# A change to a kernel

A Trainium2 kernel in Tile for eight cores. Each change is traced through the code before it is run; then its result is given, and at the end why.

## The inputs

From the reference program:

~~~python
D_MODEL = 2048
BATCH = 1
SEQ = 512
DEPTH = 1
MIX_WIDTH = D_MODEL
DIFF_WIDTH = MIX_WIDTH // 2
MLA_WIDTH = MIX_WIDTH - DIFF_WIDTH
DH_DIFF = 64
DV_DIFF = 2 * DH_DIFF
H_DIFF = DIFF_WIDTH // DV_DIFF
QK_NOPE = 128
QK_ROPE = 64
QK_HEAD = QK_NOPE + QK_ROPE
V_MLA = 128
H_MLA = MLA_WIDTH // V_MLA
Q_LORA = 512
KV_LORA = 256
ROPE_THETA = 10000.0
D_FF = ((8 * D_MODEL + 3 * 256 - 1) // (3 * 256)) * 256
REL_BUCKETS = 32
REL_MAX_DIST = 128
Q_BLOCK = 128
EPS = 1e-6
Q_DIFF_COLS = H_DIFF * 2 * DH_DIFF
K_DIFF_COLS = H_DIFF * 2 * DH_DIFF
V_DIFF_COLS = H_DIFF * DV_DIFF
IN_COLS = Q_DIFF_COLS + K_DIFF_COLS + V_DIFF_COLS + Q_LORA + KV_LORA + QK_ROPE
kernel_name = "hybrid_diffattn_mla_adaln_encoder"
_drawn_inputs = setup_float32
def setup_float32(seed: int = 0) -> dict:
    key = jax.random.key(0)
    ks = jax.random.split(key, 24)
    f32 = jnp.float32
    L = DEPTH
    def w(k, shape, fan_in, scale=1.0):
        return jax.random.normal(k, shape, f32) * (scale * fan_in ** -0.5)
    def gain(k, shape):
        return 1.0 + 0.02 * jax.random.normal(k, shape, f32)
    return {
        "x": jax.random.normal(ks[0], (BATCH, SEQ, D_MODEL), f32),
        "c": jax.random.normal(ks[1], (BATCH, D_MODEL), f32),
        "rel_bias": 0.5 * jax.random.normal(ks[2], (REL_BUCKETS, H_DIFF), f32),
        "w_ada": w(ks[3], (L, D_MODEL, 6 * D_MODEL), D_MODEL, 0.5),
        "b_ada": 0.1 * jax.random.normal(ks[4], (L, 6 * D_MODEL), f32),
        "g_norm1": gain(ks[5], (L, D_MODEL)),
        "w_in": w(ks[6], (L, D_MODEL, IN_COLS), D_MODEL),
        "g_q_diff": gain(ks[7], (L, DH_DIFF)),
        "g_k_diff": gain(ks[8], (L, DH_DIFF)),
        "lambda_vecs": 0.1 * jax.random.normal(ks[9], (L, 4, DH_DIFF), f32),
        "g_subln": gain(ks[10], (L, DV_DIFF)),
        "g_q_a": gain(ks[11], (L, Q_LORA)),
        "w_q_b": w(ks[12], (L, Q_LORA, H_MLA * QK_HEAD), Q_LORA),
        "g_kv_a": gain(ks[13], (L, KV_LORA)),
        "w_kv_b": w(ks[14], (L, KV_LORA, H_MLA * (QK_NOPE + V_MLA)), KV_LORA),
        "g_q_mla": gain(ks[15], (L, QK_HEAD)),
        "g_k_mla": gain(ks[16], (L, QK_HEAD)),
        "w_out": w(ks[17], (L, MIX_WIDTH, D_MODEL), MIX_WIDTH),
        "g_norm2": gain(ks[18], (L, D_MODEL)),
        "w_gate": w(ks[19], (L, D_MODEL, D_FF), D_MODEL),
        "w_up": w(ks[20], (L, D_MODEL, D_FF), D_MODEL),
        "w_down": w(ks[21], (L, D_FF, D_MODEL), D_FF),
    }
def setup_float32(seed=0):
    import zlib
    import numpy as np
    out = dict(_drawn_inputs(seed))
    spreads = {}
    factors = {'rel_bias': 3.503,
     'g_norm1': 8.0,
     'g_q_diff': 8.0,
     'g_k_diff': 8.0,
     'lambda_vecs': 8.0,
     'g_subln': 24.239,
     'g_q_a': 8.0,
     'w_q_b': 3.462,
     'g_kv_a': 8.0,
     'g_q_mla': 8.0,
     'g_k_mla': 8.0,
     'g_norm2': 8.0}
    for name, (base, spread) in spreads.items():
        noise = np.random.default_rng([zlib.crc32(name.encode()), seed]).standard_normal(out[name].shape)
        drawn = base * np.exp(spread * noise) if base else spread * noise
        out[name] = __import__('jax').numpy.asarray(drawn.astype(out[name].dtype))
    for name, factor in factors.items():
        out[name] = (out[name] * factor).astype(out[name].dtype)
    return out
def setup_inputs():
    return {k: jnp.asarray(v).astype(jnp.bfloat16) for k, v in setup_float32(0).items()}
~~~

## The kernel

This version passes the check below. Parts that the changes do not touch are left out, as marked.

~~~python
import math
import numpy as np
import ml_dtypes
from concourse import mybir
import concourse.bass as bass
from concourse.expressions import smin
AF = mybir.ActivationFunctionType
ALU = mybir.AluOpType
AX = mybir.AxisListType
BF = mybir.dt.bfloat16
F32 = mybir.dt.float32
FH = mybir.dt.float16
G = [list(range(8))]
EPS = 1e-6
S, D, FF = 512, 2048, 5632
# ... lines 16 to 31 left out
def _consts():
    bf = ml_dtypes.bfloat16
    p = np.arange(128)
    ident = np.eye(128)
    blk = (p[:, None] // 64 == p[None, :] // 64).astype(np.float64)
    ones = np.ones((128, 128))
    perm = np.zeros((128, 128))
# ... lines 39 to 50 left out
    cs = np.concatenate([c, c, -s, s], axis=0).astype(np.float32)
    return cb, onehot.astype(bf), cs
def kernel(tc, ins, outs):
# ... lines 54 to 57 left out
    d_oh = nc.inline_tensor(oh_np, name="k_oh")
    d_cs = nc.inline_tensor(cs_np, name="k_cs")
    d_f = nc.dram_tensor("k_f", [1, 1024], BF)
    KB = 1024
    from contextlib import ExitStack
    es = ExitStack()
# ... lines 64 to 66 left out
    def B(shape, dt, off, name):
        return big.tile(shape, dt, name=name, offset=off)
    def P(shape, dt, name):
        return per.tile(shape, dt, name=name)
    def PS(shape, name, dt=F32):
        return psum.tile(shape, dt, name=name, tag="b")
    lat_g = B([128, 8, 512], FH, 0, "lat_g")
    at_gd = B([128, 8, 512], BF, 8 * KB, "at_gd")
    at_gm = B([128, 8, 512], BF, 16 * KB, "at_gm")
    A0 = 80 * KB
    x_sb = B([128, 4, 2048], BF, A0, "x_sb")
    hT = B([128, 16, 512], FH, A0 + 16 * KB, "hT")
    wl = B([128, 16, 128], BF, A0 + 32 * KB, "wl")
    wq = B([128, 16, 128], BF, A0 + 36 * KB, "wq")
    wk = B([128, 16, 128], BF, A0 + 40 * KB, "wk")
    wv = B([128, 16, 128], BF, A0 + 44 * KB, "wv")
    ada_off = [A0 + 48 * KB, A0 + 56 * KB, A0 + 64 * KB, 72 * KB]
    cb = P([128, 768], BF, "cb")
    ident, blk, ones, perm, dup, flip = [cb[:, i * 128:(i + 1) * 128] for i in range(6)]
    cs = P([128, 512], F32, "cs")
# ... lines 87 to 89 left out
    colA = P([128, 32], F32, "colA")
    colB = P([128, 13], F32, "colB")
    AB = P([128, 2], F32, "AB")
    Ag = P([128, 8, 2], F32, "Ag")
    B1g = P([128, 8, 2], FH, "B1g")
    B2 = P([128, 2], F32, "B2")
    B2g = P([128, 8, 2], F32, "B2g")
    A2 = P([128, 2], F32, "A2")
    gt1 = P([128, 2], F32, "gt1")
    gt2 = P([128, 2], F32, "gt2")
    xTs = P([128, 2, 512], BF, "xTs")
# ... lines 101 to 103 left out
    nlam = P([128, 1], F32, "nlam")
    mega = es.enter_context(ExitStack())
    att = mega.enter_context(tc.sbuf_pool(name="att", bufs=1))
    def T(shape, dt, name, tag=None, bufs=None):
        return att.tile(shape, dt, name=name, tag=tag or name, bufs=bufs)
    rot = {}
    def RT(shape, dt, name, base, size, n):
        c = rot.get(name, 0)
        rot[name] = c + 1
        return B(shape, dt, base + size * (c % n), f"{name}_{c}")
    dma_hist = []
    def paced(out_, in_, depth=3):
        d = nc.sync.dma_start(out=out_, in_=in_)
        if len(dma_hist) >= depth:
            tc.add_manual_dep(d.ins, dma_hist[-depth].ins.name, SYNC, reason="pace")
        dma_hist.append(d)
    def load(out_, in_):
        nc.sync.dma_start(out=out_, in_=in_)
    smalls = []
    ET = mybir.EngineType
    order = es.enter_context(ExitStack())
    order.enter_context(tc.manual_schedule(engines={ET.SP}))
    CE = {ET.PE, ET.Activation, ET.DVE}
    front = ExitStack()
    front.enter_context(tc.manual_schedule(engines=CE))
# ... lines 129 to 132 left out
    load(rowsA[0:16, :], ins["c"][0].rearrange("(a b) -> a b", b=128))
    load(x_sb[:, 0, :], ins["x"][0, 0:128, :])
    load(cb[:], d_cb[:, :])
    for t in range(1, 4):
        dma_hist.append(nc.sync.dma_start(out=x_sb[:, t, :], in_=ins["x"][0, t * 128:(t + 1) * 128, :]))
    pid = nc.sync.partition_id()
    mod0 = ins["w_ada"][0]
    win = ins["w_in"][0]
    loff = smin(pid * 128, 704)
    ada = {}
    def load_ada(m, slot, parts=4):
        tl = B([128, 16, 256], BF, ada_off[slot], f"ada{m}")
        ada[m] = tl
        n = 16 // parts
        for h in range(parts):
            if smalls:
                load(*smalls.pop(0))
            paced(tl[:, h * n:(h + 1) * n, :],
                  mod0[h * n * 128:(h + 1) * n * 128, bass.ds(pid * 256 + m * 2048, 256)].rearrange("(t p) c -> p t c", p=128))
    def load_win(tl, base, hs=(0, 4, 8, 12)):
        for h in hs:
            if smalls:
                load(*smalls.pop(0))
            paced(tl[:, h:h + 4, :], win[h * 128:(h + 4) * 128, bass.ds(base, 128)].rearrange("(t p) c -> p t c", p=128))
    wqb = T([128, 4, 192], FH, "wqb")
    wqs = T([128, 4, 128], FH, "wqs")
    wkv = T([128, 2, 256], FH, "wkv")
    oh = B([32, 1024], BF, A0 + 72 * KB, "oh")
    relb = T([32, 1], BF, "relb")
    lam_in = T([128, 256], BF, "lam_in")
    xsl = T([128, 4, 256], BF, "xsl")
    bview = ins["b_ada"].rearrange("o (m c) -> (o m) c", m=6)
    for j in range(2):
        load(rowsA[16 + 6 * j:22 + 6 * j, :], bview[:, bass.ds(pid * 256 + j * 128, 128)])
# ... lines 167 to 174 stand in the diff
    small(rowsB[4:6, :], ins["g_kv_a"].rearrange("o (a b) -> (o a) b", b=128))
    row = lambda n, a, b, r, off=0: small(rowsB[r:r + 1, off:off + b - a], ins[n][:, a:b])
    for base, nm in ((6, "g_q_mla"), (8, "g_k_mla")):
        row(nm, 0, 128, base)
        row(nm, 128, 192, base + 1, 64)
# ... lines 180 to 187 stand in the diff
    def rsqrt(dst, src, scale, post=0.0, eps=EPS):
        nc.scalar.activation(dst, src, AF.Ln, scale=scale, bias=eps)
        nc.scalar.activation(dst, dst, AF.Exp, scale=-0.5, bias=post)
    ss = T([128, 4], F32, "ss")
    rs = T([128, 4], F32, "rs")
    def sumsq(eng, t, c0, c1, dst):
        jk = B([128, c1 - c0], BF, 24 * KB + 4 * KB * t + 2 * c0, f"junk{t}_{c0}")
        src = x_sb[:, t, c0:c1]
        if eng == 0:
            nc.scalar.activation(jk[:], src, AF.Square, accum_out=dst)
        else:
            nc.vector.tensor_tensor_reduce(out=jk[:], in0=src, in1=src, scale=1.0, scalar=0.0,
                                           op0=ALU.mult, op1=ALU.add, accum_out=dst)
    cact = T([16, 128], FH, "cact")
    cT = P([128, 16], FH, "cT")
    ce = T([16, 128], F32, "ce")
    nc.scalar.activation(ce[:], rowsA[0:16, :], AF.Exp, scale=-1.0)
    nc.vector.tensor_scalar(out=ce[:], in0=ce[:], scalar1=1.0, scalar2=None, op0=ALU.add)
    nc.vector.reciprocal(ce[:], ce[:])
    nc.vector.tensor_tensor(out=cact[:], in0=rowsA[0:16, :], in1=ce[:], op=ALU.mult)
    nc.vector.tensor_copy(identH[:], ident)
    nc.vector.tensor_copy(identF[:], ident)
    pc = PS([128, 16], "pc", FH)
# ... lines 211 to 214 left out
    def trans(t):
        for h in range(2):
            pt = PS([128, 8, 128], f"pt{t}{h}", BF)
            pts[t, h] = pt
            for k in range(8):
                kk = h * 8 + k
                nc.tensor.transpose(pt[:, k, :], x_sb[:, t, kk * 128:(kk + 1) * 128], ident)
# ... lines 222 to 238 left out
    rsqrt(rs[:], ss[:], 1.0 / D, eps=epsb[:])
    pa = PS([128, 32], "pa", BF)
    nc.tensor.transpose(pa[:], rowsA[:], ident[0:32, 0:32])
    nc.vector.tensor_copy(colA[:], pa[:])
    bcol = lambda m: colA[:, 16 + m:28:6]
    mv_hook, anchor = [], []
    def matvec(m):
        pm = PS([128, 2], f"pm{m}")
        for j in range(2):
            for k in range(16):
                i_ = nc.tensor.matmul(pm[:, j:j + 1], ada[m][:, k, j * 128:(j + 1) * 128], cT[:, k:k + 1], start=k == 0, stop=k == 15)
                if mv_hook:
                    mv_hook[0](i_)
        return pm
    def modcol(m, dst):
        nc.vector.tensor_tensor(out=dst, in0=matvec(m)[:], in1=bcol(m), op=ALU.add)
    b1g = T([128, 2], F32, "b1g")
    def modscale(m, g, dst):
        nc.vector.scalar_tensor_tensor(out=b1g[:], in0=bcol(m), scalar=1.0, in1=g, op0=ALU.add, op1=ALU.mult)
        pm = matvec(m)
        nc.vector.tensor_tensor(out=dst, in0=pm[:], in1=g, op=ALU.mult)
        nc.vector.tensor_tensor(out=dst, in0=dst, in1=b1g[:], op=ALU.add)
    modscale(1, colA[:, 28:30], AB[:, 0:2])
    pwm = PS([128, 512], "pwm")
# ... lines 263 to 283 stand in the diff
    xA = P([128, 2, 512], F32, "xA")
    gA = P([128, 2], F32, "gA")
    wmh = []
    def fw(f, k):
        if f == 10:
            return wmh[0][:, k, :]
        i = f // 2
        if i < 2:
            return wgu[f % 2, 0][:, k, i * 128:(i + 1) * 128]
        return wgu[f % 2, 1][:, k, (i - 2) * 128:(i - 1) * 128]
    def ffn_bias(f0, f1):
        pbf = PS([128, f1 - f0], f"pbf{f0}")
        for f in range(f0, f1):
            for k in range(16):
                i_ = nc.tensor.matmul(pbf[:, f - f0:f - f0 + 1], fw(f, k), b2b[:, k // 2, k % 2:k % 2 + 1], start=k == 0, stop=k == 15)
                if mv_hook:
                    mv_hook[0](i_)
        nc.vector.tensor_copy(biasg[:, f0:f1], pbf[:])
    wgu = {}
    rg = dict(replica_groups=G)
    with tc.collective(shared_outs=[Ag[:], B1g[:], lat_g[:], at_gd[:], at_gm[:], B2g[:]], sems=6, **rg) as cc:
        def gather(sem, dst, src, pat="R p f -> S p R f"):
            n = cc.remote_dma_broadcast_einops(dst, src, remote_sem=cc.sems[sem], repeat=pat)
            cc.wait_inc(cc.sems[sem], n, acquire=[dst])
        gather(0, Ag[:], AB[:, 0:2])
        prs_ = PS([128, 512], "prs")
        def rs_row(t):
            dr = T([128, 128], FH, "dr", bufs=4)
# ... lines 312 to 321 stand in the diff
                nc.tensor.matmul(p[:], w[:, k, :], hT[:, k, :], start=k == 0, stop=k == 15)
        pl = PS([128, 512], "pl")
        proj(wl, pl, 0, 16)
        for t in range(4):
# ... lines 326 to 335 stand in the diff
            return t_
        def bias(w, i):
            pb_ = PS([128, 1], f"pb{i}")
            for k in range(16):
# ... lines 340 to 380 stand in the diff
        nc.vector.tensor_tensor(out=gqk[:], in0=colB[:, 10:11], in1=colB[:, 11:12], op=ALU.mult)
# ... lines 382 to 410 stand in the diff
        wo = B([128, 16, 256], BF, 72 * KB, "wo")
        for h in range(0, 16, 4):
            paced(wo[:, h:h + 4, :], ins["w_out"][0, h * 128:(h + 4) * 128, :].rearrange("(t p) c -> p t c", p=128))
        for b, (c0, c1) in enumerate(((0, 256), (256, 704))):
            for n, nm in enumerate(("w_gate", "w_up")):
                w_ = B([128, 16, c1 - c0], BF, ([24, 40][b] + n * (c1 - c0) // 32) * KB, f"w{n}{b}")
                wgu[n, b] = w_
# ... lines 418 to 459 stand in the diff
            def pv_():
# ... lines 461 to 543 stand in the diff
            sl = slice(i * 128, (i + 1) * 128)
            nc.tensor.matmul(pss[:, 0, i:i + 1], sqn[:, sl], o1, start=True, stop=False)
            nc.tensor.matmul(pss[:, 0, i:i + 1], sqp[:, sl], ones[0:64, 0:1], start=False, stop=True)
            for k in range(4):
# ... lines 548 to 640 stand in the diff
        pgb = PS([128, 256], "pgb")
        for j in range(2):
            nc.vector.tensor_scalar(out=dgf[j][:], in0=identF[:], scalar1=gt2[:, j:j + 1], scalar2=None, op0=ALU.mult)
            nc.tensor.matmul(pgb[:, j * 128:(j + 1) * 128], onesF[:], dgf[j][:], start=True, stop=True)
        nc.scalar.copy(gbc[:], pgb[:])
    mega.close()
    wdp = es.enter_context(tc.sbuf_pool(name="wdp", bufs=1, reuse_waits="tile"))
    wd = wdp.tile([128, 8, 5, 256], BF, name="wd")
    wdm = wdp.tile([128, 8, 256], BF, name="wdm")
    act_g = [B([128, 8, 512], BF, A0 + 8 * KB * j, f"act_g{j}") for j in range(5)]
    actm_g = B([128, 8, 256], BF, A0 + 40 * KB, "actm_g")
    u_g = [B([128, 8, 512], BF, A0 + 44 * KB + 8 * KB * j, f"u_g{j}") for j in range(2)]
    out_g = [B([128, 8, 256], BF, A0 + 60 * KB + 4 * KB * j, f"out_g{j}") for j in range(4)]
# ... lines 654 to 656 left out
    def F(shape, dt, name, tag=None, bufs=None):
        o, n, b = FO[tag or name]
        return RT(shape, dt, tag or name, int(o * KB), int(n * KB), b)
    with tc.collective(shared_outs=[t[:] for t in act_g + [actm_g] + u_g + out_g + [st_g]], sems=13, **rg) as cc:
        def gather(sem, dst, src, pat="R p f -> S p R f"):
            n = cc.remote_dma_broadcast_einops(dst, src, remote_sem=cc.sems[sem], repeat=pat)
            cc.wait_inc(cc.sems[sem], n, acquire=[dst])
        pst = PS([1, 512], "pstat")
        for j in range(2):
            u = F([128, 512], BF, "u", bufs=2)
            nc.vector.scalar_tensor_tensor(out=u[:], in0=pw[j][:], scalar=gA[:, j:j + 1], in1=xA[:, j, :], op0=ALU.mult, op1=ALU.add)
            gather(j, u_g[j][:], u[:])
            nc.vector.scalar_tensor_tensor(out=x1T[:, j, :], in0=pw[j][:], scalar=gt1[:, j:j + 1], in1=xTs[:, j, :],
                                           op0=ALU.mult, op1=ALU.add)
            sq = F([128, 512], BF, "sq1", bufs=2)
            nc.scalar.activation(sq[:], x1T[:, j, :], AF.Square)
            nc.tensor.matmul(pst[:], ones[:, 0:1], sq[:], start=j == 0, stop=j == 1)
        st = F([1, 512], BF, "st")
        trig = nc.vector.tensor_copy(st[:], pst[:])
        wm = B([128, 16, 128], BF, 68 * KB, "wm")
        wmh.append(wm)
        nc.vector.tensor_copy(wm[:, :, 0:64], wgu[0, 1][:, :, 384:448])
        nc.vector.tensor_copy(wm[:, :, 64:128], wgu[1, 1][:, :, 384:448])
        n0 = len(dma_hist)
        load_ada(5, 3)
        wdr = ins["w_down"][0].rearrange("(r f) c -> r f c", r=8)
        for r in range(8):
            paced(wd[:, r, :, :], wdr[r, 0:640, :].rearrange("(j p) c -> p j c", p=128))
        for h in range(2):
            paced(wdm[h * 64:(h + 1) * 64, :, :], wdr[:, 640:704, :].rearrange("r p c -> p r c"))
# ... lines 687 to 693 stand in the diff
            for j in range(2):
                nc.tensor.transpose(px[:, j * 128:(j + 1) * 128], x1T[:, j, t * 128:(t + 1) * 128], identF[:])
            nc.scalar.copy(xr[:, t, :], px[:])
        R2 = F([128, 512], F32, "R2")
        def make_r2():
            p = PS([128, 512], "pr2")
            nc.tensor.matmul(p[:], ones[0:8, :], st_g[:], start=True, stop=True)
            rsqrt(R2[:], p[:], 1.0 / D, eps=epsb[:])
# ... lines 702 to 706 left out
        def evac(pg, pu, i):
            gt = F([128, 512], F32, "gt", bufs=2)
            sl_ = F([128, 512], F32, "sil", bufs=2)
            ut = F([128, 512], F32, "ut", bufs=2)
            nc.vector.tensor_tensor(out=gt[:], in0=pg[:], in1=R2[:], op=ALU.mult)
            nc.scalar.activation(sl_[:], gt[:], AF.Silu, bias=biasg[:, 2 * i:2 * i + 1])
            nc.vector.tensor_tensor(out=ut[:], in0=pu[:], in1=R2[:], op=ALU.mult)
            nc.vector.scalar_tensor_tensor(out=actl[i][:], in0=ut[:], scalar=biasg[:, 2 * i + 1:2 * i + 2], in1=sl_[:],
                                           op0=ALU.add, op1=ALU.mult)
            gather(3 + i, act_g[i][:], actl[i][:])
        pf_ = {}
        for f in range(4):
            pf_[f] = PS([128, 512], f"pf{f}")
# ... lines 720 to 726 left out
        for i in range(2, 5):
            ps_ = [PS([128, 512], f"pf{2 * i}"), PS([128, 512], f"pf{2 * i + 1}")]
# ... lines 729 to 737 left out
        gt = F([128, 512], F32, "gt", bufs=2)
        sl_ = F([128, 512], F32, "sil", bufs=2)
        nc.vector.tensor_tensor(out=gt[:], in0=pmx[:], in1=R2[:], op=ALU.mult)
        nc.scalar.activation(sl_[64:128, :], gt[0:64, :], AF.Silu, bias=biasg[0:64, 10:11])
        for h in range(2):
            hs = slice(h * 256, (h + 1) * 256)
            nc.vector.scalar_tensor_tensor(out=actm[h * 64:(h + 1) * 64, :], in0=gt[64:128, hs], scalar=biasg[64:128, 10:11],
                                           in1=sl_[64:128, hs], op0=ALU.add, op1=ALU.mult)
        gather(8, actm_g[:], actm[:])
# ... lines 747 to 757 left out
        down(0, range(4))
        down(1, range(4))
        for t in range(4):
            p = pd[t]
            down(t, (4, 5) if t < 2 else range(6))
            o1_ = F([128, 256], F32, "o1", bufs=2)
            ob = F([128, 256], BF, "ob", bufs=2)
            nc.vector.tensor_tensor(out=o1_[:], in0=p[:], in1=gbc[:], op=ALU.mult)
# ... lines 766 to 771 stand in the diff
~~~

## The check

Each version is built for the chip and then run in the instruction-level simulator with its race detector on. The run must end, and the outputs must be finite and agree with the reference within bounds. A version can fail by a data race, a semaphore race, a deadlock, NaN or inf, wrong values, a read of memory that it has not written, or a refusal by the build. The simulator fills memory that was never written with NaN and refuses most reads of bytes that still belong to an earlier tile. Tile gives a tile its slot at its first write; tiles of one tag take their slots in the order in which the code first writes them, while other ready work may be reordered; a deadlock over slots is found when the kernel is built. The race detector takes semaphore waits and drains, with what follows from them, as order. Queue order serves between TensorE's matmuls and transposes, except in the row-tile case below; on another engine it does not order a compute instruction's write after an earlier compute instruction's read, whatever the distance. It also counts as data races, when nothing orders them, two engines on one PSUM bank and 32-partition quadrant, reads included; two matmuls from different row tiles of one tiling mode into one bank and quadrant; and two Pool instructions in which different Q7 cores both read or both write the same 16 partitions, the cores being counted from each operand's start partition. A wait on an engine's compute instruction covers its earlier compute instructions. Most reads of SBUF or PSUM bytes last written under another tensor's name are refused, padding included.

## Change 1, to the kernel above

~~~diff
--- before.py
+++ after.py
@@ -167,8 +167,6 @@
     load(rowsA[28:30, :], ins["g_norm1"].rearrange("o (a b) -> (o a) b", b=128))
     load(rowsA[30:32, :], ins["g_norm2"].rearrange("o (a b) -> (o a) b", b=128))
     load_ada(1, 0)
-    load(oh[:], d_oh[:, :])
-    load(relb[:], ins["rel_bias"][:, :])
     def small(out_, in_):
         smalls.append((out_, in_))
     small(rowsB[0:4, :], ins["g_q_a"].rearrange("o (a b) -> (o a) b", b=128))
@@ -180,8 +178,10 @@
     row("g_q_diff", 0, 64, 10, 64)
     row("g_k_diff", 0, 64, 11, 64)
     row("g_subln", 0, 128, 12)
+    small(oh[:], d_oh[:, :])
+    small(relb[:], ins["rel_bias"][:, :])
+    load_ada(0, 1)
     load_win(wl, loff + 3072)
-    load_ada(0, 1)
     epsb = P([128, 1], F32, "epsb")
     nc.vector.memset(epsb[:], EPS)
     nc.gpsimd.memset(onesF[:], 1.0)
@@ -263,21 +263,16 @@
     for _ in range(6):
         nc.tensor.matmul(pwm[:], ident, cb[:, 0:512], start=True, stop=True)
     frow = B([1, 1024], BF, A0 + 74 * KB, "frow")
-    for h in range(2):
-        pf = PS([1, 512], f"pf{h}")
-        nc.tensor.matmul(pf[:], relb[:], oh[:, h * 512:(h + 1) * 512], start=True, stop=True)
-        nc.scalar.copy(frow[:, h * 512:(h + 1) * 512], pf[:])
+    tfl = T([128, 896], BF, "tfl")
+    load_win(wk, pid * 128 + 1024)
     smalls.append((d_f[:, :], frow[:]))
-    load_win(wk, pid * 128 + 1024)
-    tfl = T([128, 896], BF, "tfl")
-    load_win(wq, pid * 128, (0, 4))
-    smalls.append((tfl[:], bass.AP(d_f, 0, [[1, 128], [1, 896]])))
-    load_win(wq, pid * 128, (8, 12))
+    smalls.append((lam_in[:], ins["lambda_vecs"].rearrange("o a b -> o (a b)").to_broadcast([128, 256])))
+    load_win(wq, pid * 128)
+    load(tfl[:], bass.AP(d_f, 0, [[1, 128], [1, 896]]))
+    paced(wkv[:].bitcast(BF), ins["w_kv_b"][0].rearrange("(t p) c -> p t c", p=128))
     paced(wqb[:].bitcast(BF), ins["w_q_b"][0].rearrange("(t p) c -> p t c", p=128))
-    paced(wkv[:].bitcast(BF), ins["w_kv_b"][0].rearrange("(t p) c -> p t c", p=128))
     paced(cs[:], d_cs[:, :])
     load_win(wv, pid * 128 + 2048)
-    load(lam_in[:], ins["lambda_vecs"].rearrange("o a b -> o (a b)").to_broadcast([128, 256]))
     paced(xsl[:], ins["x"][0, :, bass.ds(pid * 256, 256)].rearrange("(t p) c -> p t c", p=128))
     load_ada(4, 2)
     b2b = P([128, 8, 2], FH, "b2b")
@@ -312,10 +307,15 @@
             nc.vector.tensor_scalar(out=dr[:], in0=ident, scalar1=rs[:, t:t + 1], scalar2=None, op0=ALU.mult)
             drs.append(dr)
         drs = []
+        B1 = T([128, 2], FH, "B1")
+        pm0 = matvec(0)
         for k in range(16):
             if k in (8, 12):
                 rs_row((k - 8) // 2)
                 rs_row((k - 8) // 2 + 1)
+            if k == 6:
+                nc.vector.tensor_tensor(out=B1[:], in0=pm0[:], in1=bcol(0), op=ALU.add)
+                gather(5, B1g[:], B1[:])
             nc.vector.tensor_scalar(out=hT[:, k, :], in0=hB[:, k, :], scalar1=Ag[:, k // 2, k % 2:k % 2 + 1], scalar2=None, op0=ALU.mult)
         def proj(w, p, k0, k1):
             for k in range(k0, k1):
@@ -326,10 +326,11 @@
             nc.tensor.matmul(prs_[:, t * 128:(t + 1) * 128], ones, drs[t][:], start=True, stop=True)
         rsb = T([128, 512], F32, "rsb")
         nc.scalar.copy(rsb[:], prs_[:])
-        B1 = T([128, 2], FH, "B1")
-        modcol(0, B1[:])
-        gather(5, B1g[:], B1[:])
         bsb = T([128, 4], F32, "bsb")
+        for h in range(2):
+            pf = PS([1, 512], f"pf{h}")
+            nc.tensor.matmul(pf[:], relb[:], oh[:, h * 512:(h + 1) * 512], start=True, stop=True)
+            nc.scalar.copy(frow[:, h * 512:(h + 1) * 512], pf[:])
         def unscale(p, name):
             t_ = T([128, 512], F32, "un_" + name, tag="un", bufs=2)
             nc.vector.tensor_tensor(out=t_[:], in0=p[:], in1=rsb[:], op=ALU.mult)
@@ -340,41 +341,42 @@
                 nc.tensor.matmul(pb_[:], w[:, k, :], B1g[:, k // 2, k % 2:k % 2 + 1], start=k == 0, stop=k == 15)
             nc.vector.tensor_copy(bsb[:, i:i + 1], pb_[:])
             return bsb[:, i:i + 1]
-        pk = PS([128, 512], "pk")
-        proj(wk, pk, 0, 8)
-        lat = T([128, 512], FH, "lat")
-        bl = bias(wl, 0)
-        tl = unscale(pl, "l")
-        nc.scalar.activation(lat[:], tl[:], AF.Identity, bias=bl)
-        gather(1, lat_g[:], lat[:])
-        proj(wk, pk, 8, 16)
-        bk = bias(wk, 1)
-        def rstd_bc(p, n):
+        def rstd_act(p, n):
             r = RT([128, 512], F32, "rbc", A0, 2 * KB, 3)
             rsqrt(r[:], p[:], 1.0 / n, eps=epsb[:])
+            return r
+        def rstd_dve(p, n):
+            r = RT([128, 512], F32, "rbc", A0, 2 * KB, 3)
+            nc.vector.tensor_scalar(out=r[:], in0=p[:], scalar1=n * EPS, scalar2=-0.5, op0=ALU.add, op1=ALU.pow)
             return r
         def square(p, b, name):
             sq = T([128, 512], BF, "sq_" + name, tag="sq", bufs=3)
             nc.scalar.activation(sq[:], p[:], AF.Square, bias=b)
             return sq
-        def stat(sq, m, n):
+        def stat(sq, m):
             pst = PS([128, 512], "pst")
             nc.tensor.matmul(pst[:], m, sq[:], start=True, stop=True)
-            return rstd_bc(pst, n)
-        tk = unscale(pk, "k")
-        sqk_ = square(tk, bk, "k")
+            return pst
         pb = PS([128, 13], "pb", BF)
         nc.tensor.transpose(pb[:], rowsB[:], ident[0:13, 0:13])
-        nc.vector.tensor_copy(colB[:], pb[:])
         cpe = T([128, 2], BF, "cpe")
         cdf = T([128, 2], BF, "cdf")
-        nc.vector.tensor_copy(cpe[:], pb[:, 7:10:2])
-        nc.vector.tensor_copy(cdf[:], pb[:, 10:12])
-        pq = PS([128, 512], "pq")
-        proj(wq, pq, 0, 4)
+        nc.scalar.copy(colB[:], pb[:])
+        nc.scalar.copy(cpe[:], pb[:, 7:10:2])
+        nc.scalar.copy(cdf[:], pb[:, 10:12])
         pe2 = PS([128, 4], "pe2")
         nc.tensor.matmul(pe2[:, 0:2], perm, cpe[:], start=True, stop=True)
         nc.tensor.matmul(pe2[:, 2:4], dup, cdf[:], start=True, stop=True)
+        bl = bias(wl, 0)
+        tl = unscale(pl, "l")
+        lat = T([128, 512], FH, "lat")
+        nc.scalar.activation(lat[:], tl[:], AF.Identity, bias=bl)
+        gather(1, lat_g[:], lat[:])
+        pk = PS([128, 512], "pk")
+        proj(wk, pk, 0, 16)
+        bk = bias(wk, 1)
+        tk = unscale(pk, "k")
+        sqk_ = square(tk, bk, "k")
         nc.vector.tensor_copy(colB[:, 7:10:2], pe2[:, 0:2])
         nc.vector.tensor_copy(colB[:, 10:12], pe2[:, 2:4])
         gqk, csub = T([128, 1], F32, "gqk"), T([128, 1], F32, "csub")
@@ -382,29 +384,23 @@
         nc.vector.tensor_scalar(out=gqk[:], in0=gqk[:], scalar1=-0.125, scalar2=None, op0=ALU.mult)
         nc.vector.tensor_scalar(out=csub[:], in0=colB[:, 12:13], scalar1=0.8, scalar2=None, op0=ALU.mult)
         nc.vector.tensor_scalar(out=colB[:, 6:8], in0=colB[:, 6:8], scalar1=2.0 ** -6, scalar2=None, op0=ALU.mult)
-        for k in range(4):
-            nc.gpsimd.tensor_scalar(out=wqb[:, k, :], in0=wqb[:, k, :].bitcast(BF), scalar1=colB[:, k:k + 1], scalar2=0.0, op0=ALU.mult, op1=ALU.add)
-        for k in range(2):
-            nc.gpsimd.tensor_scalar(out=wkv[:, k, :], in0=wkv[:, k, :].bitcast(BF), scalar1=colB[:, 4 + k:5 + k], scalar2=0.0, op0=ALU.mult, op1=ALU.add)
-        nc.gpsimd.tensor_copy(wqs[:, :, 0:64], wqb[:, :, 128:192])
-        nc.gpsimd.tensor_copy(wqs[:, :, 64:96], wqb[:, :, 160:192])
-        nc.gpsimd.tensor_copy(wqs[:, :, 96:128], wqb[:, :, 128:160])
-        proj(wq, pq, 4, 10)
-        rk_ = stat(sqk_, blk, 64)
+        nc.vector.tensor_scalar(out=colB[:, 4:6], in0=colB[:, 4:6], scalar1=16.0, scalar2=None, op0=ALU.mult)
+        pq = PS([128, 512], "pq")
+        proj(wq, pq, 0, 8)
+        rk_ = rstd_act(stat(sqk_, blk), 64)
         kT = T([128, 512], FH, "kT")
         nc.vector.scalar_tensor_tensor(out=kT[:], in0=tk[:], scalar=bk, in1=rk_[:], op0=ALU.add, op1=ALU.mult)
         nc.vector.tensor_scalar(out=kT[:], in0=kT[:], scalar1=gqk[:], scalar2=None, op0=ALU.mult)
-        proj(wq, pq, 10, 16)
+        proj(wq, pq, 8, 16)
         bq = bias(wq, 2)
         tq = unscale(pq, "q")
         sqq_ = square(tq, bq, "q")
-        rq_ = stat(sqq_, blk, 64)
-        qT = T([128, 512], FH, "qT")
-        nc.vector.scalar_tensor_tensor(out=qT[:], in0=tq[:], scalar=bq, in1=rq_[:], op0=ALU.add, op1=ALU.mult)
         tb = T([128, 896], BF, "tb")
         for h in range(2):
             pf = PS([128, 448], f"pg{h}")
             nc.tensor.matmul(pf[:], flip, tfl[:, h * 448:(h + 1) * 448], start=True, stop=True)
+            if h == 0:
+                rq_ = rstd_act(stat(sqq_, blk), 64)
             nc.scalar.copy(tb[:, h * 448:(h + 1) * 448], pf[:])
         load_ada(2, 0)
         load_ada(3, 1)
@@ -418,42 +414,72 @@
                 st = 4 - 2 * b
                 for h in range(0, 16, st):
                     paced(w_[:, h:h + st, :], ins[nm][0, h * 128:(h + st) * 128, c0:c1].rearrange("(t p) c -> p t c", p=128))
-        st_ = {}
+        ls = T([128, 2], F32, "ls")
+        def lam():
+            for n in range(2):
+                lj = T([128, 64], F32, "lj", bufs=2)
+                nc.vector.tensor_tensor_reduce(out=lj[:], in0=lam_in[:, n * 128:n * 128 + 64], in1=lam_in[:, n * 128 + 64:n * 128 + 128],
+                                               scale=1.0, scalar=0.0, op0=ALU.mult, op1=ALU.add, accum_out=ls[:, n:n + 1])
+            nc.scalar.activation(ls[:], ls[:], AF.Exp)
+            nc.vector.tensor_tensor(out=nlam[:], in0=ls[:, 1:2], in1=ls[:, 0:1], op=ALU.subtract)
+            nc.vector.tensor_scalar(out=nlam[:], in0=nlam[:], scalar1=0.2, scalar2=None, op0=ALU.subtract)
+        sqv = B([128, 2, 512], BF, A0 + 10 * KB, "sqv")
+        sqc = B([128, 4, 512], BF, A0 + 6 * KB, "sqc")
+        kn = B([128, 512], FH, A0 + 34 * KB, "kn")
+        kr = B([128, 512], FH, A0 + 35 * KB, "kr")
+        qn = B([128, 512], FH, A0 + 32 * KB, "qn")
+        qp = B([128, 512], FH, A0 + 33 * KB, "qp")
+        knT = B([128, 512], FH, A0 + 72 * KB, "knT")
+        kpT = B([128, 512], FH, A0 + 73 * KB, "kpT")
+        vm = B([128, 4, 128], BF, A0 + 75 * KB, "vm")
+        sqn = B([128, 512], BF, A0 + 12 * KB, "sqn")
+        sqp = B([64, 512], BF, A0 + 13 * KB, "sqp")
+        sqk = B([128, 512], BF, A0 + 14 * KB, "sqk")
+        sqkp = B([64, 512], BF, A0 + 15 * KB, "sqkp")
+        qT = T([128, 512], FH, "qT")
+        vd = T([128, 4, 128], BF, "vd")
+        u1 = T([128, 4], F32, "u1")
+        rq = T([128, 4], F32, "rq")
+        rvp = T([128, 4], F32, "rvp")
+        def probs():
+            c = rot.get("pr", 0)
+            rot["pr"] = c + 1
+            c %= 9
+            return B([128, 512], BF, A0 + (36 + c) * KB if c < 5 else (68 + c - 5) * KB, f"pr{rot['pr']}")
+        dst_ = {}
         def dlog(i):
-            prs = []
             sm = T([128, 2], F32, "smd", bufs=3)
-            pls = []
+            pls, prs = [], []
             for c in range(2):
                 pl_ = PS([128, 512], "plg")
                 r0 = c * 64
                 nc.tensor.matmul(pl_[:], qT[r0:r0 + 64, i * 128:(i + 1) * 128], kT[r0:r0 + 64, :], start=True, stop=True)
                 pls.append(pl_)
             for c in range(2):
-                pl_ = pls[c]
                 nm = T([128, 1], F32, "nm", bufs=4)
                 o0 = 384 - 128 * i
-                nc.vector.tensor_tensor_reduce(out=pl_[:], in0=pl_[:], in1=tb[:, o0:o0 + 512], scale=1.0, scalar=3.0e38,
+                nc.vector.tensor_tensor_reduce(out=pls[c][:], in0=pls[c][:], in1=tb[:, o0:o0 + 512], scale=1.0, scalar=3.0e38,
                                                op0=ALU.add, op1=ALU.min, accum_out=nm[:])
-                pr = RT([128, 512], BF, "pr", A0 + 36 * KB, KB, 5)
-                nc.scalar.activation(pr[:], pl_[:], AF.Exp, scale=-1.0, bias=nm[:], accum_out=sm[:, c:c + 1])
+                pr = probs()
+                nc.scalar.activation(pr[:], pls[c][:], AF.Exp, scale=-1.0, bias=nm[:], accum_out=sm[:, c:c + 1])
                 prs.append(pr)
+            dst_[i] = (prs, sm)
+        def ddiag(i):
+            prs, sm = dst_[i]
             rc = T([128, 2], F32, "rcd", bufs=3)
             nc.vector.reciprocal(rc[:], sm[:])
-            nc.vector.tensor_tensor(out=rc[:, 1:2], in0=rc[:, 1:2], in1=nlam[:], op=ALU.mult)
-            dgs = []
-            for c in range(2):
-                dg = T([128, 128], BF, "dg", bufs=6)
-                nc.vector.tensor_scalar(out=dg[:], in0=ident, scalar1=rc[:, c:c + 1], scalar2=None, op0=ALU.mult)
-                dgs.append(dg)
-            st_[i] = list(zip(prs, dgs))
-        def att_t(i, parts, po, v):
+            dgs = [T([128, 128], BF, "dg", bufs=6) for _ in range(2)]
+            nc.vector.tensor_scalar(out=dgs[0][:], in0=ident, scalar1=rc[:, 0:1], scalar2=None, op0=ALU.mult)
+            nc.vector.tensor_scalar(out=dgs[1][:], in0=ident, scalar1=rc[:, 1:2], scalar2=nlam[:], op0=ALU.mult, op1=ALU.mult)
+            dst_[i] = list(zip(prs, dgs))
+        def att_t(i, parts, po, v, eng):
             aT = RT([128, 4, 128], BF, "aT", A0 + 41 * KB, KB, 3)
             pT = PS([128, 4, 128], "pT")
             for kt in range(4):
                 for n, (pr, dg) in enumerate(parts):
                     nc.tensor.matmul(pT[:, kt, :], pr[:, kt * 128:(kt + 1) * 128], dg[:],
                                      start=n == 0, stop=n == len(parts) - 1)
-            if i % 2:
+            if eng:
                 nc.scalar.copy(aT[:], pT[:])
             else:
                 nc.vector.tensor_copy(aT[:], pT[:])
@@ -461,83 +487,82 @@
                 for kt in range(4):
                     nc.tensor.matmul(po[:, i * 128:(i + 1) * 128], v[:, kt, :], aT[:, kt, :], start=kt == 0, stop=kt == 3)
             return pv_
-        lj = T([128, 64], F32, "lj", bufs=2)
-        lj2 = T([128, 64], F32, "lj", bufs=2)
-        ls = T([128, 2], F32, "ls")
-        def lam():
-            nc.vector.tensor_tensor_reduce(out=lj[:], in0=lam_in[:, 0:64], in1=lam_in[:, 64:128], scale=1.0, scalar=0.0,
-                                           op0=ALU.mult, op1=ALU.add, accum_out=ls[:, 0:1])
-            nc.vector.tensor_tensor_reduce(out=lj2[:], in0=lam_in[:, 128:192], in1=lam_in[:, 192:256], scale=1.0, scalar=0.0,
-                                           op0=ALU.mult, op1=ALU.add, accum_out=ls[:, 1:2])
-            nc.scalar.activation(ls[:], ls[:], AF.Exp)
-            nc.vector.tensor_tensor(out=nlam[:], in0=ls[:, 1:2], in1=ls[:, 0:1], op=ALU.subtract)
-            nc.vector.tensor_scalar(out=nlam[:], in0=nlam[:], scalar1=0.2, scalar2=None, op0=ALU.subtract)
-        lam()
-        front.close()
-        def vproj():
-            pv = PS([128, 512], "pv")
-            proj(wv, pv, 0, 16)
-            bv = bias(wv, 3)
-            vT = T([128, 512], BF, "vT")
-            tv = unscale(pv, "v")
-            nc.scalar.activation(vT[:], tv[:], AF.Identity, bias=bv)
-            pvt = PS([128, 4, 128], "pvt", BF)
-            for i in range(4):
-                nc.tensor.transpose(pvt[:, i, :], vT[:, i * 128:(i + 1) * 128], ident)
-            nc.scalar.copy(vd[:], pvt[:])
-        vd = T([128, 4, 128], BF, "vd")
-        sqv = B([128, 2, 512], BF, A0 + 10 * KB, "sqv")
-        sqc = B([128, 4, 512], BF, A0 + 6 * KB, "sqc")
+        sm_ = {}
+        def mlog(i):
+            sl = slice(i * 128, (i + 1) * 128)
+            pl_ = PS([128, 512], "plg")
+            nc.tensor.matmul(pl_[:], qn[:, sl], knT[:], start=True, stop=False)
+            nc.tensor.matmul(pl_[:], qp[:, sl], kpT[:], start=False, stop=True)
+            nm = T([128, 1], F32, "nm", bufs=4)
+            nc.vector.tensor_reduce(out=nm[:], in_=pl_[:], axis=AX.X, op=ALU.max, negate=True)
+            nc.vector.tensor_tensor(out=nm[:], in0=nm[:], in1=rq[:, i:i + 1], op=ALU.mult)
+            pr = probs()
+            sm = T([128, 1], F32, "smm", bufs=4)
+            nc.scalar.activation(pr[:], pl_[:], AF.Exp, scale=rq[:, i:i + 1], bias=nm[:], accum_out=sm[:])
+            sm_[i] = (pr, sm)
+        def mdiag(i):
+            pr, sm = sm_[i]
+            rc = T([128, 1], F32, "rcm", bufs=2)
+            nc.vector.reciprocal(rc[:], sm[:])
+            dg = T([128, 128], BF, "dg", bufs=6)
+            nc.vector.tensor_scalar(out=dg[:], in0=ident, scalar1=rc[:], scalar2=None, op0=ALU.mult)
+            sm_[i] = [(pr, dg)]
+        nc.gpsimd.tensor_tensor(out=sqc[:], in0=lat_g[:, 0:4, :], in1=lat_g[:, 0:4, :], op=ALU.mult)
         nc.vector.tensor_tensor(out=sqv[:], in0=lat_g[:, 4:6, :], in1=lat_g[:, 4:6, :], op=ALU.mult)
-        nc.gpsimd.tensor_tensor(out=sqc[:], in0=lat_g[:, 0:4, :], in1=lat_g[:, 0:4, :], op=ALU.mult)
+        pst2 = PS([128, 512], "pst")
+        for k in range(2):
+            nc.tensor.matmul(pst2[:], ones, sqv[:, k, :], start=k == 0, stop=k == 1)
+        pkp = PS([128, 512], "pkp")
+        nc.tensor.matmul(pkp[:], perm, lat_g[:, 6, :], start=True, stop=True)
+        nc.scalar.activation(sqkp[:], pkp[0:64, :], AF.Square)
+        for k in range(2):
+            nc.vector.tensor_scalar(out=wkv[:, k, :], in0=wkv[:, k, :].bitcast(BF), scalar1=colB[:, 4 + k:5 + k], scalar2=None, op0=ALU.mult)
+        nc.vector.scalar_tensor_tensor(out=qT[:], in0=tq[:], scalar=bq, in1=rq_[:], op0=ALU.add, op1=ALU.mult)
         pzk = PS([128, 512], "pzk")
         for k in range(2):
             nc.tensor.matmul(pzk[:], wkv[:, k, 0:128], lat_g[:, 4 + k, :], start=k == 0, stop=k == 1)
-        pst2 = PS([128, 512], "pst")
-        for k in range(2):
-            nc.tensor.matmul(pst2[:], ones, sqv[:, k, :], start=k == 0, stop=k == 1)
-        r1 = rstd_bc(pst2, 256)
-        kn = B([128, 512], FH, A0 + 34 * KB, "kn")
+        r1 = rstd_dve(pst2, 256)
         nc.vector.tensor_tensor(out=kn[:], in0=pzk[:], in1=r1[:], op=ALU.mult)
         dlog(0)
-        pkp = PS([128, 512], "pkp")
-        nc.tensor.matmul(pkp[:], perm, lat_g[:, 6, :], start=True, stop=True)
-        sqkp = B([64, 512], BF, A0 + 15 * KB, "sqkp")
-        nc.scalar.activation(sqkp[:], pkp[0:64, :], AF.Square)
-        kr = B([128, 512], FH, A0 + 35 * KB, "kr")
-        nc.vector.scalar_tensor_tensor(out=kr[:], in0=pkp[:], scalar=colB[:, 9:10], in1=cs[:], op0=ALU.mult, op1=ALU.mult)
-        dlog(1)
-        vproj()
-        po = PS([128, 512], "po")
-        pz = [PS([128, 512], "pzn"), PS([128, 512], "pzp")]
-        for k in range(4):
-            nc.tensor.matmul(pz[0][:], wqb[:, k, 0:128], lat_g[:, k, :], start=k == 0, stop=k == 3)
-        pv_ = att_t(0, st_[0], po, vd)
-        for k in range(4):
-            nc.tensor.matmul(pz[1][:], wqs[:, k, :], lat_g[:, k, :], start=k == 0, stop=k == 3)
-        sqn = B([128, 512], BF, A0 + 12 * KB, "sqn")
-        sqp = B([64, 512], BF, A0 + 13 * KB, "sqp")
-        nc.scalar.activation(sqn[:], pz[0][:], AF.Square)
-        nc.scalar.activation(sqp[:], pz[1][0:64, :], AF.Square)
-        qn = B([128, 512], FH, A0 + 32 * KB, "qn")
-        qp = B([128, 512], FH, A0 + 33 * KB, "qp")
-        nc.scalar.mul(qn[:], pz[0][:], colB[:, 6:7])
-        nc.vector.scalar_tensor_tensor(out=qp[:], in0=pz[1][:], scalar=colB[:, 7:8], in1=cs[:], op0=ALU.mult, op1=ALU.mult)
-        pv_()
-        dlog(2)
-        sqk = B([128, 512], BF, A0 + 14 * KB, "sqk")
         nc.vector.tensor_tensor(out=sqk[:], in0=kn[:], in1=kn[:], op=ALU.mult)
         pst3 = PS([128, 512], "pst")
         nc.tensor.matmul(pst3[:], ones, sqk[:], start=True, stop=False)
         nc.tensor.matmul(pst3[:], ones[0:64, :], sqkp[:], start=False, stop=True)
-        rk = rstd_bc(pst3, 192)
+        for k in range(4):
+            nc.vector.tensor_scalar(out=wqb[:, k, :], in0=wqb[:, k, :].bitcast(BF), scalar1=colB[:, k:k + 1], scalar2=None, op0=ALU.mult)
+        nc.vector.tensor_copy(wqs[:, :, 0:64], wqb[:, :, 128:192])
+        nc.vector.tensor_copy(wqs[:, :, 64:96], wqb[:, :, 160:192])
+        nc.vector.tensor_copy(wqs[:, :, 96:128], wqb[:, :, 128:160])
+        pz = [PS([128, 512], "pzn"), PS([128, 512], "pzp")]
+        for k in range(4):
+            nc.tensor.matmul(pz[0][:], wqb[:, k, 0:128], lat_g[:, k, :], start=k == 0, stop=k == 3)
+        for k in range(4):
+            nc.tensor.matmul(pz[1][:], wqs[:, k, :], lat_g[:, k, :], start=k == 0, stop=k == 3)
+        lam()
+        nc.vector.scalar_tensor_tensor(out=kr[:], in0=pkp[:], scalar=colB[:, 9:10], in1=cs[:], op0=ALU.mult, op1=ALU.mult)
+        dlog(1)
+        rk = rstd_act(pst3, 192)
         pkd = PS([128, 512], "pkd")
         nc.tensor.matmul(pkd[:], dup, kr[:], start=True, stop=True)
-        knT = B([128, 512], FH, A0 + 72 * KB, "knT")
-        kpT = B([128, 512], FH, A0 + 73 * KB, "kpT")
+        nc.vector.scalar_tensor_tensor(out=qp[:], in0=pz[1][:], scalar=colB[:, 7:8], in1=cs[:], op0=ALU.mult, op1=ALU.mult)
+        nc.scalar.activation(sqn[:], pz[0][:], AF.Square)
+        nc.scalar.activation(sqp[:], pz[1][0:64, :], AF.Square)
+        nc.scalar.mul(qn[:], pz[0][:], colB[:, 6:7])
+        ddiag(0)
+        pv = PS([128, 512], "pv")
+        proj(wv, pv, 0, 16)
+        bv = bias(wv, 3)
+        vT = T([128, 512], BF, "vT")
         nc.vector.scalar_tensor_tensor(out=knT[:], in0=kn[:], scalar=colB[:, 8:9], in1=rk[:], op0=ALU.mult, op1=ALU.mult)
         nc.vector.tensor_tensor(out=kpT[:], in0=pkd[:], in1=rk[:], op=ALU.mult)
-        pv_ = att_t(1, st_[1], po, vd)
+        dlog(2)
+        tv = unscale(pv, "v")
+        nc.scalar.activation(vT[:], tv[:], AF.Identity, bias=bv)
+        pvt = PS([128, 4, 128], "pvt", BF)
+        for i in range(4):
+            nc.tensor.transpose(pvt[:, i, :], vT[:, i * 128:(i + 1) * 128], ident)
+        nc.scalar.copy(vd[:], pvt[:])
+        ddiag(1)
         pss = PS([128, 3, 4], "pss")
         o1 = ones[:, 0:1]
         for i in range(4):
@@ -548,93 +573,72 @@
                 nc.tensor.matmul(pss[:, 1, i:i + 1], sqc[:, k, sl], o1, start=k == 0, stop=k == 3)
             for k in range(2):
                 nc.tensor.matmul(pss[:, 2, i:i + 1], sqv[:, k, sl], o1, start=k == 0, stop=k == 1)
-        u1 = T([128, 4], F32, "u1")
-        rq = T([128, 4], F32, "rq")
-        rvp = T([128, 4], F32, "rvp")
+        po = PS([128, 512], "po")
+        dlog(3)
         nc.vector.tensor_scalar(out=u1[:], in0=pss[:, 1, :], scalar1=192.0 * EPS / 512.0, scalar2=192.0 * EPS * EPS, op0=ALU.mult, op1=ALU.add)
         nc.vector.tensor_tensor(out=u1[:], in0=pss[:, 0, :], in1=u1[:], op=ALU.add)
-        nc.scalar.activation(rq[:], u1[:], AF.Ln, scale=2.0 ** -12)
-        nc.scalar.activation(rq[:], rq[:], AF.Exp, scale=-0.5)
-        rsqrt(rvp[:], pss[:, 2, :], 1.0 / 256, eps=epsb[:])
-        pv_()
-        dlog(3)
+        nc.vector.tensor_scalar(out=rq[:], in0=u1[:], scalar1=2.0 ** -12, scalar2=-0.5, op0=ALU.mult, op1=ALU.pow)
+        nc.vector.tensor_scalar(out=rvp[:], in0=pss[:, 2, :], scalar1=256.0 * EPS, scalar2=-0.5, op0=ALU.add, op1=ALU.pow)
+        pv0 = att_t(0, dst_[0], po, vd, 0)
+        ddiag(2)
+        pv1 = att_t(1, dst_[1], po, vd, 1)
+        pv0()
+        mlog(0)
+        pv1()
+        ddiag(3)
+        pv2 = att_t(2, dst_[2], po, vd, 0)
+        mlog(1)
+        pv2()
+        pv3 = att_t(3, dst_[3], po, vd, 1)
         pvm = PS([128, 4, 128], "pvm")
         for i in range(4):
             for k in range(2):
                 nc.tensor.matmul(pvm[:, i, :], lat_g[:, 4 + k, i * 128:(i + 1) * 128], wkv[:, k, 128:256], start=k == 0, stop=k == 1)
-        vm = B([128, 4, 128], BF, A0 + 75 * KB, "vm")
+        pv3()
+        sqo = square(po, 0.0, "o")
+        mdiag(0)
+        mlog(2)
+        pso = stat(sqo, ones)
         for i in range(4):
             nc.scalar.mul(vm[:, i, :], pvm[:, i, :], rvp[:, i:i + 1])
-        pv_ = att_t(2, st_[2], po, vd)
-        sm_ = {}
-        def mlog(i):
-            sl = slice(i * 128, (i + 1) * 128)
-            pl_ = PS([128, 512], "plg")
-            anchor.insert(0, nc.tensor.matmul(pl_[:], qn[:, sl], knT[:], start=True, stop=False))
-            nc.tensor.matmul(pl_[:], qp[:, sl], kpT[:], start=False, stop=True)
-            nm = T([128, 1], F32, "nm", bufs=4)
-            nc.vector.tensor_reduce(out=nm[:], in_=pl_[:], axis=AX.X, op=ALU.max, negate=True)
-            nc.vector.tensor_tensor(out=nm[:], in0=nm[:], in1=rq[:, i:i + 1], op=ALU.mult)
-            pr = RT([128, 512], BF, "pr", A0 + 36 * KB, KB, 5)
-            sm = T([128, 1], F32, "smm", bufs=2)
-            nc.scalar.activation(pr[:], pl_[:], AF.Exp, scale=rq[:, i:i + 1], bias=nm[:], accum_out=sm[:])
-            rc = T([128, 1], F32, "rcm", bufs=2)
-            nc.vector.reciprocal(rc[:], sm[:])
-            dg = T([128, 128], BF, "dg", bufs=6)
-            nc.vector.tensor_scalar(out=dg[:], in0=ident, scalar1=rc[:], scalar2=None, op0=ALU.mult)
-            sm_[i] = [(pr, dg)]
-        pv_()
-        mlog(0)
-        pv_ = att_t(3, st_[3], po, vd)
-        mlog(1)
-        NS = mybir.DependencyInfo(mybir.DependencyClass.NoSync, mybir.DependencyReason.DATA)
-        def late(i):
-            tc.add_manual_dep(i.ins, anchor[0].ins.name, NS, reason="order")
-        mv_hook.append(late)
-        modscale(4, colA[:, 30:32], A2[:])
-        modcol(2, gt1[:])
-        nc.vector.tensor_tensor(out=gA[:], in0=gt1[:], in1=A2[:], op=ALU.mult)
-        modcol(3, B2[:])
-        for j in range(2):
-            px = PS([128, 4, 128], f"px{j}", BF)
-            for t in range(4):
-                late(nc.tensor.transpose(px[:, t, :], xsl[:, t, j * 128:(j + 1) * 128], ident))
-            nc.scalar.copy(xTs[:, j, :], px[:].rearrange("p a b -> p (a b)"))
-            nc.vector.tensor_scalar(out=xA[:, j, :], in0=px[:].rearrange("p a b -> p (a b)"), scalar1=A2[:, j:j + 1], scalar2=None, op0=ALU.mult)
-        mv_hook.clear()
-        gather(4, B2g[:], B2[:])
-        nc.vector.tensor_copy(b2b[:], B2g[:])
-        pv_()
-        sqo = square(po, 0.0, "o")
-        ro = stat(sqo, ones, 128)
+        ro = rstd_act(pso, 128)
         od = T([128, 512], BF, "od")
         nc.vector.scalar_tensor_tensor(out=od[:], in0=po[:], scalar=csub[:], in1=ro[:], op0=ALU.mult, op1=ALU.mult)
         gather(2, at_gd[:], od[:])
         pom = PS([128, 512], "pom")
-        pv0 = att_t(0, sm_[0], pom, vm)
-        mlog(2)
+        mdiag(1)
+        mlog(3)
+        pv0 = att_t(0, sm_[0], pom, vm, 1)
+        pv1 = att_t(1, sm_[1], pom, vm, 0)
+        mdiag(2)
         pv0()
-        pv1 = att_t(1, sm_[1], pom, vm)
-        mlog(3)
         pv1()
-        pv2 = att_t(2, sm_[2], pom, vm)
+        pv2 = att_t(2, sm_[2], pom, vm, 0)
+        mdiag(3)
         pv2()
-        pv3 = att_t(3, sm_[3], pom, vm)
+        pv3 = att_t(3, sm_[3], pom, vm, 1)
         pv3()
-        mv_hook.append(late)
-        ffn_bias(0, 4)
-        mv_hook.clear()
         om = B([128, 512], BF, A0 + 74 * KB, "om")
         nc.scalar.copy(om[:], pom[:])
         gather(3, at_gm[:], om[:])
-        back = es.enter_context(ExitStack())
-        back.enter_context(tc.manual_schedule(engines=CE))
+        modscale(4, colA[:, 30:32], A2[:])
+        modcol(2, gt1[:])
+        nc.vector.tensor_tensor(out=gA[:], in0=gt1[:], in1=A2[:], op=ALU.mult)
+        for j in range(2):
+            px = PS([128, 4, 128], f"px{j}", BF)
+            for t in range(4):
+                nc.tensor.transpose(px[:, t, :], xsl[:, t, j * 128:(j + 1) * 128], ident)
+            nc.scalar.copy(xTs[:, j, :], px[:].rearrange("p a b -> p (a b)"))
+            nc.vector.tensor_scalar(out=xA[:, j, :], in0=px[:].rearrange("p a b -> p (a b)"), scalar1=A2[:, j:j + 1], scalar2=None, op0=ALU.mult)
+        modcol(3, B2[:])
+        gather(4, B2g[:], B2[:])
         pw = [PS([128, 512], f"pw{j}") for j in range(2)]
         for src, base in ((at_gd, 0), (at_gm, 8)):
             for j in range(2):
                 for h in range(8):
                     nc.tensor.matmul(pw[j][:], wo[:, base + h, j * 128:(j + 1) * 128], src[:, h, :],
                                      start=base + h == 0, stop=base + h == 15)
+        nc.vector.tensor_copy(b2b[:], B2g[:])
     dgf = [P([128, 128], F32, f"dgf{j}") for j in range(2)]
     def gt2_bc():
         modcol(5, gt2[:])
@@ -687,7 +691,7 @@
         for d in dma_hist[n0:n0 + 3]:
             tc.add_manual_dep(d.ins, trig.ins.name, SYNC, reason="pace")
         gather(2, st_g[:], st[:], "R p f -> S (R p) f")
-        ffn_bias(4, 11)
+        ffn_bias(0, 11)
         xr = F([128, 4, 256], F32, "xr")
         for t in range(4):
             px = PS([128, 256], f"pxr{t}")
@@ -766,6 +770,6 @@
             nc.vector.tensor_tensor(out=ob[:], in0=o1_[:], in1=xr[:, t, :], op=ALU.add)
             gather(9 + t, out_g[t][:], ob[:])
             nc.sync.dma_start(out=out[0, t * 128:(t + 1) * 128, :].rearrange("p (r c) -> p r c", r=8), in_=out_g[t][:])
-    back.close()
+    front.close()
     order.close()
     es.close()
~~~

### Trace

1. Hunks in order.
 - Hunk 1 and 2: `oh` and `relb` loads turn from direct `load` into `small` entries; `load_ada(0, 1)` moves ahead of `load_win(wl, ...)`.
 - Hunk 3: the two `pf` matmuls and the copies into `frow` go away here; `smalls` gets `(d_f, frow)` and `lam_in`; `tfl` becomes a direct `load` after `load_win(wq)`; `wkv`/`wqb` loads swap.
 - Hunk 4: `matvec(0)` and `gather(5, B1g...)` move into the `hT` loop.
 - Hunk 5: the `pf`/`frow` block reappears after `rsb`.
 - Hunk 6, 7: latent/k/q projections reordered; `rstd_act`, `rstd_dve`; `colB[:, 4:6]` times 16; Pool scaling of `wqb`, `wkv` removed.
 - Hunk 8: `probs()` with nine slots; `dlog`/`ddiag`, `att_t` with `eng`, `lam`.
 - Hunk 9, 10: MLA section rewritten, `late` hooks dropped, `front` stays open, modulation moved after `gather(3)`.
 - Hunk 11, 12: `ffn_bias(0, 11)` in one go; `front.close()` at the end.

2. The `smalls` queue, run by hand. Entries before the first pop are `g_q_a` (1), `g_kv_a` (2), four from the loop over `g_q_mla`, `g_k_mla` (6), `g_q_diff`, `g_k_diff`, `g_subln` (9), `oh` (10), `relb` (11).
 `load_ada(1, 0)` runs before any append and pops nothing. `load_ada(0, 1)` has `parts=4` and pops 1 to 4. `load_win(wl, ...)` has four trips and pops 5 to 8. `load_win(wk, ...)` pops `g_subln`, `oh`, `relb` on its first three trips and finds the list empty on the fourth.
 Cross-check on the old code: nine entries, eight popped by `wl` and `ada0`, one left, so `wk` popped `g_subln` and then the store to `d_f`. That agrees with its passing order.

3. After `load_win(wk)`: `smalls.append((d_f[:, :], frow[:]))`, then `lam_in`. `load_win(wq, pid * 128)` on trip h=0 executes `load(*smalls.pop(0))`, that is `nc.sync.dma_start(out=d_f, in_=frow)`; trip h=4 loads `lam_in`; trips 8 and 12 pop nothing. Then `load(tfl[:], bass.AP(d_f, 0, ...))` is traced.
 Question: who has written `frow` by then? The name is created by `frow = B([1, 1024], BF, A0 + 74 * KB, "frow")` shortly before. The only writers are `nc.scalar.copy(frow[:, h * 512:(h + 1) * 512], pf[:])`, now inside the collective block after `nc.scalar.copy(rsb[:], prs_[:])`. That text runs later than the `load_win(wq)` call.

4. Can the later copy still come before the store? Dependencies are recorded from accesses as instructions are traced. A read traced before the write gives a write-after-read edge: the ScalarE copy waits for the store, not the reverse. SP is under `manual_schedule(engines={ET.SP})`, so the store keeps its place ahead of the `tfl` load. `pace` edges only join `paced` DMAs, and `load` does not carry one. No `add_manual_dep` ties the store to the copy, and such an edge would close a cycle with the recorded one.
 Could the append be deferred by hidden lines filling the queue? Lines 222 to 238 stand before `wk`, and the old count in step 2 leaves no sign of additional entries; moreover the store would have to be popped after the `pf` loop, whereas `tfl` is loaded directly right after `wq`, so the read of `d_f` precedes the write either way.

5. What the bytes hold. `frow` spans A0+74 KB to A0+76 KB. `oh` is [32,1024] bf16, 2 KB, at A0+72 to A0+74, so it does not cover it. `ada` slot 2 ends at A0+72. `kpT`, `om`, `vm` come later. Nothing printed wrote A0+74..76 earlier, so the store reads memory never written under this name. From there `d_f`, `tfl`, `tb` and every differential logit would be NaN, but the read itself is met first.

6. `probs()` slots: c=0..4 lie at A0+36..41, c=5..8 at 68..72 KB absolute. `wgu` ends at 54+14=68 KB and `wo` starts at 72 KB, so the four high slots are free; `wm` at 68 KB comes after. `dlog(0..3)` take c=0..7, `mlog(0)` c=8, `mlog(1)` c=0 after `att_t(0)`, `mlog(3)` c=2 after `att_t(1)`. `wq` and `wk` are last read before `dlog(0)`. This closes.

7. `rbc` rotation of three: `rk_` slot 0, `rq_` 1, `r1` 2, `rk` 0 after `kT`, `ro` 1 after `qT`. `aT` rotation: the fourth tile reuses slot 0 after `pv0`, the seventh after `pv3`. Both close on the program order of the reads.

8. `rstd_dve`: `(sum + 256·EPS)^-0.5` is 1/16 of the true reciprocal root; `colB[:, 4:6]` times 16 puts the factor into `wkv`, used by `kn` and by `pvm` with `rvp`. Values agree.

9. Operands: `kr` and `qp` take one PSUM tensor each plus `cs` in SBUF; `u1` reads one PSUM slice. VectorE is limited to one PSUM tensor input by the Trainium skill (PSUM page), and each complies. Pool's `sqc` reads SBUF only.

10. Weighing: the pieces of steps 6, 7 and 9 and the arithmetic of step 8 hold. The store of `frow` to `d_f` is issued in code order before any instruction writes `frow`, on every schedule, with the reverse edge recorded. The forecast is a read of unwritten memory at that DMA.

Verdict before the run: it reads memory that it has not written, or goes out of bounds (chance of passing: 4 in 100).

### Result

The version read memory that it had not written, or went out of bounds.

~~~text
concourse.bass_interp.WorkerFailure: Worker process crashed during simulation: 1 (exit code 1), 2 (exit code 1), 3 (exit code 1), 4 (exit code 1), 5 (exit code 1), 6 (exit code 1), 7 (exit code 1), 8 (exit code 1)
Worker 1 raised RuntimeError: Attempt to read data for sbuf tensor frow_338 (id: 57) accessed memory that's uninitialized
(The other workers' errors are in this exception's `raised`, and on stderr.)
~~~

## Why change 1 failed

Another version passed the same check. Against the failing version (the hunks that bear on the fault; 4 others are left out):

~~~diff
--- before.py
+++ after.py
@@ -178,8 +178,8 @@
     row("g_q_diff", 0, 64, 10, 64)
     row("g_k_diff", 0, 64, 11, 64)
     row("g_subln", 0, 128, 12)
-    small(oh[:], d_oh[:, :])
-    small(relb[:], ins["rel_bias"][:, :])
+    smalls.insert(0, (relb[:], ins["rel_bias"][:, :]))
+    smalls.insert(0, (oh[:], d_oh[:, :]))
     load_ada(0, 1)
     load_win(wl, loff + 3072)
     epsb = P([128, 1], F32, "epsb")
@@ -264,6 +264,10 @@
         nc.tensor.matmul(pwm[:], ident, cb[:, 0:512], start=True, stop=True)
     frow = B([1, 1024], BF, A0 + 74 * KB, "frow")
     tfl = T([128, 896], BF, "tfl")
+    for h in range(2):
+        pf = PS([1, 512], f"pf{h}")
+        nc.tensor.matmul(pf[:], relb[:], oh[:, h * 512:(h + 1) * 512], start=True, stop=True)
+        nc.scalar.copy(frow[:, h * 512:(h + 1) * 512], pf[:])
     load_win(wk, pid * 128 + 1024)
     smalls.append((d_f[:, :], frow[:]))
     smalls.append((lam_in[:], ins["lambda_vecs"].rearrange("o a b -> o (a b)").to_broadcast([128, 256])))
@@ -327,10 +331,6 @@
         rsb = T([128, 512], F32, "rsb")
         nc.scalar.copy(rsb[:], prs_[:])
         bsb = T([128, 4], F32, "bsb")
-        for h in range(2):
-            pf = PS([1, 512], f"pf{h}")
-            nc.tensor.matmul(pf[:], relb[:], oh[:, h * 512:(h + 1) * 512], start=True, stop=True)
-            nc.scalar.copy(frow[:, h * 512:(h + 1) * 512], pf[:])
         def unscale(p, name):
             t_ = T([128, 512], F32, "un_" + name, tag="un", bufs=2)
             nc.vector.tensor_tensor(out=t_[:], in0=p[:], in1=rsb[:], op=ALU.mult)
~~~

The message names `frow`: an SBUF tensor read while uninitialized. Its only printed reader is the store queued by `smalls.append((d_f[:, :], frow[:]))`. `load_win(wq, pid * 128)` pops that entry on its first trip and issues `nc.sync.dma_start(out=d_f, in_=frow)`. The only writers, `nc.scalar.copy(frow[:, h * 512:(h + 1) * 512], pf[:])`, are now traced far later, after `nc.scalar.copy(rsb[:], prs_[:])`. Tile derives dependencies from access history in code order, so the store gets no wait on the copies; the copies come after it. The store reads bytes that nothing wrote under that name.

In the passing kernel the `pf` loop stood before the append. The repair puts it back there, before `load_win(wk, ...)`, and moves `oh` and `relb` to the front of `smalls`, so `load_ada(0, 1)` loads them before the matmuls read them. That is a cure. The `rstd_dve`, `pow` and factor-16 edits do not touch `frow`.

A chip would be harmed: by the code, whatever lay in those bytes goes through `d_f` into `tfl` and `tb`, the differential bias. The deciding rule, order by traced access, comes from Tile and the code; the message confirms the unwritten read.

The trace in hindsight. The forecast was right. Steps 3 and 4 decided it: the store popped in `load_win(wq)` precedes the writers.

Step 6 holds: `dlog` uses eight slots, `mlog(0)` c=8, `mlog(1)` c=0, `mlog(2)` c=1, `mlog(3)` c=2. Slot 2 held a tile of `dlog(1)`, and `att_t(1)` is indeed earlier, so that part stands.

Step 7 holds too: `pv0()` of the second group frees slot 1 for the eighth; the seventh tile, `att_t(2)` of `pom`, is the one in slot 0, last read by the first group's `pv3`, so the words hold.

These two details are false and change nothing. Step 1 puts `matvec(0)` inside the `hT` loop, but `pm0 = matvec(0)` stands before it, and only the add into `B1` and the gather are inside. Step 4 says that `pace` edges only join `paced` DMAs, but the first three such edges lead back to the `x_sb` loads, which are appended to `dma_hist` directly, and one later group leads back to `trig`. Step 5's "Nothing printed wrote" and step 4's guess about hidden lines rested partly on left-out lines; the message settles both.

To carry over. When a block that fills a buffer is moved later in a Tile kernel, find where each queued DMA that reads the buffer is actually issued, by counting the pops, and check that the writer is still traced before it.
